# A change to a kernel

A Trainium2 kernel in Tile for eight cores. Each change is traced through the code before it is run; then its result is given, and at the end why.

## The inputs

From the reference program:

~~~python
D_MODEL = 1024
BATCH = 1
SEQ = 512
DEPTH = 1
D_MIX = D_MODEL
CONV_W = D_MIX // 4
LRU_W = (D_MIX - CONV_W) // 2
GLA_V = D_MIX - CONV_W - LRU_W
CONV_K = 31
LRU_CONV_K = 4
LRU_BLOCKS = 6
LRU_BW = LRU_W // LRU_BLOCKS
LRU_C = 8.0
GLA_HEADS = 4
GLA_DV = GLA_V // GLA_HEADS
GLA_DK = GLA_DV // 2
GLA_RANK = 16
GLA_TAU = 16.0
GLA_CHUNK = 64
IN_WIDTH = 2 * CONV_W + 2 * LRU_W + 2 * GLA_HEADS * GLA_DK + GLA_V + GLA_RANK + GLA_V
N_GROUPS = 4
EXPERTS_PER_GROUP = 4
TOP_K = 2
D_EXPERT = D_MODEL // 2
EPS = 1e-6
kernel_name = "hybrid_conv_rglru_gla_hmoe_adaln"
~~~

The reference program's inputs, by name, type and shape, before any split over the cores:

~~~text
x: bfloat16 [1, 512, 1024]
c: bfloat16 [1, 1024]
w_ada: bfloat16 [1, 1024, 6144]
b_ada: bfloat16 [1, 6144]
g_mix: bfloat16 [1, 1024]
w_in: bfloat16 [1, 1024, 2448]
conv_dw_w: bfloat16 [1, 31, 256]
conv_dw_b: bfloat16 [1, 256]
conv_ln_g: bfloat16 [1, 256]
conv_ln_b: bfloat16 [1, 256]
lru_conv_w: bfloat16 [1, 4, 384]
lru_conv_b: bfloat16 [1, 384]
lru_w_a: bfloat16 [1, 6, 64, 64]
lru_b_a: bfloat16 [1, 384]
lru_w_i: bfloat16 [1, 6, 64, 64]
lru_b_i: bfloat16 [1, 384]
lru_lam: bfloat16 [1, 384]
gla_w_gate: bfloat16 [1, 16, 192]
gla_b_gate: bfloat16 [1, 192]
gla_norm_g: bfloat16 [1, 384]
w_out: bfloat16 [1, 1024, 1024]
g_ffn: bfloat16 [1, 1024]
w_route_group: bfloat16 [1, 1024, 4]
b_route_group: bfloat16 [1, 4]
w_route_expert: bfloat16 [1, 4, 1024, 4]
b_route_expert: bfloat16 [1, 4, 4]
w_gate: bfloat16 [1, 4, 4, 1024, 512]
w_up: bfloat16 [1, 4, 4, 1024, 512]
w_down: bfloat16 [1, 4, 4, 512, 1024]
g_final: bfloat16 [1024]
~~~

## The kernel

This version passes the check below.

~~~python
from contextlib import ExitStack
import ml_dtypes
import numpy as np
from concourse import bass, mybir
from concourse.expressions import smin
BF = mybir.dt.bfloat16
F32 = mybir.dt.float32
F16 = mybir.dt.float16
ACT = mybir.ActivationFunctionType
ALU = mybir.AluOpType
AX = mybir.AxisListType
ET = mybir.EngineType
A8 = ("core_a", "core_b", "hbm")
RG = [list(range(8))]
EPS = 1e-6
NLE = "natural_log_exp_and_others"
EXO = "exp_and_others"
def input_shard_spec():
    exp = (None, ("core_a", "core_b"), "hbm", None, None)
    return {
        "w_ada": (None, A8, None),
        "c": (None, A8),
        "w_gate": exp,
        "w_up": exp,
        "w_down": exp,
    }
def _consts():
    p = np.arange(128)
    ident = (p[:, None] == p[None, :]).astype(np.float32)
    upper = (p[:, None] < p[None, :]).astype(np.float32)
    iota = np.broadcast_to(p[None, :], (128, 128)).astype(np.float32)
    tri = (p[:, None] <= p[None, :]).astype(np.float32)
    chm = ((p[:, None] % 32) == np.arange(32)[None, :]).astype(np.float32)
    sel = np.zeros((128, 4, 64), np.float32)
    for a in range(4):
        for q in range(128):
            sel[q, a, a * 16 + q % 16] = 1.0
    pair = (p[:, None] // 32 == p[None, :] // 32).astype(np.float32)
    rest = np.concatenate([upper, iota, tri, chm, sel.reshape(128, 256), pair], axis=1)
    return ident.astype(ml_dtypes.bfloat16), rest.astype(ml_dtypes.bfloat16)
def kernel(tc, ins, outs):
    nc = tc.nc
    V, S, G, T, SP = nc.vector, nc.scalar, nc.gpsimd, nc.tensor, nc.sync
    out = outs[0]
    c_id, c_rest = _consts()
    ident_d = nc.inline_tensor(c_id, name="kc_ident")
    rest_d = nc.inline_tensor(c_rest, name="kc_rest")
    def act(o, i, f, **kw):
        return S.activation(out=o, in_=i, func=f, **kw)
    def ts(eng, o, i, s1, s2, op0, op1=None, **kw):
        if op1 is None:
            return eng.tensor_scalar(out=o, in0=i, scalar1=s1, scalar2=None, op0=op0, **kw)
        return eng.tensor_scalar(out=o, in0=i, scalar1=s1, scalar2=s2, op0=op0, op1=op1, **kw)
    def stt(o, i, s, i1, op0, op1, **kw):
        return V.scalar_tensor_tensor(out=o, in0=i, scalar=s, in1=i1, op0=op0, op1=op1, **kw)
    def tt(eng, o, a, b, op):
        return eng.tensor_tensor(out=o, in0=a, in1=b, op=op)
    def exchange(o, i, stream=None, **kw):
        with tc.collective(replica_groups=RG, shared_outs=[o], sems=1, stream=stream) as cc:
            (sem,) = cc.sems
            inc = cc.remote_dma_broadcast_einops(o, i, remote_sem=sem, **kw)
            cc.wait_inc(sem, inc, acquire=[o])
    A2A = dict(rearrange="R (a p) S f -> S (R p) a f", sizes=dict(p=16))
    es = ExitStack()
    with es:
        sb = es.enter_context(tc.sbuf_pool(name="sb", bufs=1))
        es.enter_context(tc.manual_schedule(engines={ET.PE, ET.Activation, ET.DVE, ET.SP, ET.Pool}))
        def tl(shape, dt, name):
            return sb.tile(shape, dt, name=name)
        es0 = ExitStack()
        p0 = es0.enter_context(tc.sbuf_pool(name="ph0", bufs=1))
        def t0(shape, dt, name):
            return p0.tile(shape, dt, name=name)
        ps1 = ExitStack()
        pp = ps1.enter_context(tc.psum_pool(name="pp1", bufs=1, reuse_waits="tile"))
        def pt(shape, dt, tag, bufs=1):
            return pp.tile(shape, dt, name=tag, tag=tag, bufs=bufs)
        ccol = tl([128, 1], BF, "ccol")
        G.dma_start(out=ccol[:], in_=ins["c"][0].rearrange("(p o) -> p o", o=1))
        S.preload_act_table_set(NLE)
        wa = tl([128, 6144], BF, "wa")
        wad = ins["w_ada"][0]
        ident = tl([128, 128], BF, "ident")
        S.dma_start(out=ident[:], in_=ident_d[:])
        x_sb = t0([128, 4, 1024], BF, "x_sb")
        xd = ins["x"][0]
        for j in range(2):
            SP.dma_start(out=wa[:, 1024 * j:1024 * j + 1024], in_=wad[:, 1024 * j:1024 * j + 1024])
        for a in range(4):
            SP.dma_start(out=x_sb[:, a, :], in_=xd[a * 128:(a + 1) * 128, :])
        rows2 = tl([56, 128], BF, "rows2")
        S.dma_start(out=rows2[0:48, :], in_=ins["b_ada"][0].rearrange("(j p) -> j p", p=128))
        S.dma_start(out=rows2[48:56, :], in_=ins["g_mix"][0].rearrange("(j p) -> j p", p=128))
        warm = tl([128, 512], BF, "warm")
        V.memset(warm[:], 0.0)
        kb = tl([128, 4], F32, "kb")
        for j, val in enumerate((1024 * EPS, 1e-18, 96 * EPS, EPS)):
            V.memset(kb[:, j:j + 1], val)
        onesf = tl([128, 128], F32, "onesf")
        V.memset(onesf[:], 1.0)
        onesb = tl([128, 128], BF, "onesb")
        V.memset(onesb[:], 1.0)
        wi = tl([128, 8, 432], BF, "wi")
        V.memset(wi[:, :, 240:256], 0.0)
        V.memset(wi[:, :, 176:192], 0.0)
        rows1 = tl([42, 64], BF, "rows1")
        V.memset(rows1[:], 0.0)
        wgz = tl([64, 48], BF, "wgz")
        V.memset(wgz[:], 0.0)
        def rsq(o, i, col, n):
            act(o, i, ACT.Ln, bias=kb[0:n, col:col + 1])
            act(o, o, ACT.Exp, scale=-0.5)
        def warmup(tag, n, bufs=1):
            pw_ = pt([128, 512], F32, tag, bufs)
            for j in range(n):
                T.matmul(pw_[:], warm[:, 0:128], warm[:], start=True, stop=True)
        warmup("pA", 9)
        bulk = []
        def load(o, i):
            d = SP.dma_start(out=o, in_=i)
            if len(bulk) >= 3:
                tc.add_manual_dep(d.ins, bulk[-3].ins.name,
                                  mybir.DependencyInfo(mybir.DependencyClass.Sync, mybir.DependencyReason.DATA),
                                  reason="bulk loads leave room for exchanges")
            bulk.append(d)
        gpid = G.partition_id()
        gblk = G.snap(smin(gpid, 5))
        ghead = G.snap(gpid // 2)
        G.dma_start(out=rows1[0:4, :], in_=ins["lru_conv_w"][0][:, bass.ds(gblk * 64, 64)])
        pid = SP.partition_id()
        blk = SP.snap(smin(pid, 5))
        head = SP.snap(pid // 2)
        wv = ins["w_in"][0].rearrange("(k p) c -> p k c", p=128)
        segs = [
            (0, 64, blk * 64 + 512), (64, 64, blk * 64 + 896),
            (256, 32, pid * 32), (288, 32, pid * 32 + 256), (320, 48, pid * 48 + 2064), (368, 16, None),
            (128, 48, head * 48 + 1280), (192, 48, head * 48 + 1472),
            (384, 48, pid * 48 + 1664),
        ]
        for o, w, src in segs:
            sl = slice(2048, 2064) if src is None else bass.ds(src, w)
            load(wi[:, :, o:o + w], wv[:, :, sl])
        lw = tl([64, 2, 64], BF, "lw")
        SP.dma_start(out=lw[:, 0, :], in_=ins["lru_w_a"][0][bass.ds(blk, 1), :, :].rearrange("b i j -> (b i) j"))
        SP.dma_start(out=lw[:, 1, :], in_=ins["lru_w_i"][0][bass.ds(blk, 1), :, :].rearrange("b i j -> (b i) j"))
        SP.dma_start(out=wgz[48:64, :], in_=ins["gla_w_gate"][0][:, bass.ds(head * 48, 48)])
        rows3 = tl([15, 128], BF, "rows3")
        SP.dma_start(out=rows3[12:15, :], in_=ins["gla_norm_g"][0].rearrange("(r a p) -> a r p", a=3, p=16))
        SP.dma_start(out=rows3[0:8, :], in_=ins["g_ffn"][0].rearrange("(j p) -> j p", p=128))
        SP.dma_start(out=rows3[8:10, :], in_=ins["conv_ln_g"][0].rearrange("(r a p) -> a r p", a=2, p=16))
        SP.dma_start(out=rows3[10:12, :], in_=ins["conv_ln_b"][0].rearrange("(r a p) -> a r p", a=2, p=16))
        rest = tl([128, 800], BF, "rest")
        SP.dma_start(out=rest[:], in_=rest_d[:])
        upper, iota, tri, chm = rest[:, 0:128], rest[:, 128:256], rest[:, 256:384], rest[:, 384:416]
        sel = rest[:, 416:672].rearrange("p (a m) -> p a m", a=4)
        pair = rest[:, 672:800]
        for j in range(2, 6):
            load(wa[:, 1024 * j:1024 * j + 1024], wad[:, 1024 * j:1024 * j + 1024])
        xo = tl([64, 1024], BF, "xo")
        load(xo[:], xd[bass.ds(pid * 64, 64), :])
        wr = tl([128, 8, 20], BF, "wr")
        load(wr[:, :, 0:4], ins["w_route_group"][0].rearrange("(k p) g -> p k g", p=128))
        for g in range(4):
            load(wr[:, :, 4 + 4 * g:8 + 4 * g],
                         ins["w_route_expert"][0, g].rearrange("(k p) e -> p k e", p=128))
        rb = tl([1, 20], BF, "rb")
        load(rb[:, 0:4], ins["b_route_group"][:, :])
        load(rb[:, 4:20], ins["b_route_expert"][:, :, :].rearrange("l g e -> l (g e)"))
        wo = tl([128, 9, 1024], BF, "wo")
        wod = ins["w_out"][0]
        for a in range(2):
            load(wo[:, a, :], wod[0:256, :].rearrange("(r a p) d -> a r p d", a=2, p=16)[a])
        for a in range(4):
            load(wo[0:96, 2 + a, :], wod[256:640, :].rearrange("(r a p) d -> a r p d", a=4, p=16)[a])
        for a in range(3):
            load(wo[:, 6 + a, :], wod[640:1024, :].rearrange("(r a p) d -> a r p d", a=3, p=16)[a])
        gfB = tl([64, 1024], BF, "gfB")
        load(gfB[:], ins["g_final"].rearrange("(o d) -> o d", o=1).to_broadcast([64, 1024]))
        wg = tl([128, 2, 8, 512], BF, "wg")
        wu = tl([128, 2, 8, 512], BF, "wu")
        wd = tl([128, 2, 4, 1024], BF, "wd")
        def load_expert(e):
            for w_, nm in ((wg, "w_gate"), (wu, "w_up")):
                for h in range(4):
                    load(w_[:, e, 2 * h:2 * h + 2, :],
                         ins[nm][0, 0, e].rearrange("(k p) f -> p k f", p=128)[:, 2 * h:2 * h + 2, :])
            for h in range(4):
                load(wd[:, e, h:h + 1, :],
                     ins["w_down"][0, 0, e].rearrange("(k p) f -> p k f", p=128)[:, h:h + 1, :])
        load_expert(0)
        cf = tl([128, 4], F32, "cf")
        cc2 = tl([128, 2], BF, "cc2")
        ts(V, cf[:, 0:1], ccol[:], -1.0, 80.0, ALU.mult, ALU.min)
        act(cf[:, 0:1], cf[:, 0:1], ACT.Exp)
        ts(V, cf[:, 1:2], cf[:, 0:1], 1.0, None, ALU.add)
        V.reciprocal(cf[:, 1:2], cf[:, 1:2])
        tt(V, cf[:, 2:3], cf[:, 1:2], ccol[:], ALU.mult)
        V.tensor_copy(cc2[:, 0:1], cf[:, 2:3])
        tt(V, cc2[:, 1:2], cf[:, 2:3], cc2[:, 0:1], ALU.subtract)
        identf = tl([128, 128], F32, "identf")
        part = tl([128, 48], F32, "part")
        pall1 = tl([128, 8, 16], F32, "pall1")
        pall2 = tl([128, 8, 32], F32, "pall2")
        modc = tl([128, 48], F32, "modc")
        pm = pt([128, 16, 2], F32, "pB")
        for j in range(16):
            T.matmul(pm[:, j, :], wa[:, j * 128:(j + 1) * 128], cc2[:], start=True, stop=True)
        warmup("pA", 3)
        V.tensor_reduce(out=part[:, 0:16], in_=pm[:], axis=AX.X, op=ALU.add)
        exchange(pall1[:], part[:, 0:16], stream="m1", repeat="R p f -> S p R f")
        cols2 = tl([128, 56], F32, "cols2")
        pc2 = pt([128, 56], BF, "pB")
        T.transpose(pc2[:], rows2[:], ident[0:56, 0:56])
        warmup("pA", 5)
        for j, nm in enumerate(["lru_conv_b", "lru_b_a", "lru_b_i", "lru_lam"]):
            G.dma_start(out=rows1[4 + j:5 + j, :], in_=ins[nm][:, bass.ds(gblk * 64, 64)])
        G.dma_start(out=rows1[8:9, 0:48], in_=ins["gla_b_gate"][:, bass.ds(ghead * 48, 48)])
        G.dma_start(out=rows1[9:10, 0:48], in_=ins["gla_norm_g"][:, bass.ds(gpid * 48, 48)])
        G.dma_start(out=rows1[10:41, 0:32], in_=ins["conv_dw_w"][0][:, bass.ds(gpid * 32, 32)])
        G.dma_start(out=rows1[41:42, 0:32], in_=ins["conv_dw_b"][:, bass.ds(gpid * 32, 32)])
        ss = tl([128, 4], F32, "ss")
        rinv = tl([128, 4], F32, "rinv")
        junk = t0([128, 1024], BF, "junk")
        junk2 = t0([128, 1024], BF, "junk2")
        dg = t0([128, 2, 4, 128], BF, "dg")
        def sqsum(eng, a):
            if eng is V:
                stt(junk2[:], x_sb[:, a, :], 1.0, x_sb[:, a, :], ALU.mult, ALU.mult, accum_out=ss[:, a:a + 1])
            else:
                act(junk[:], x_sb[:, a, :], ACT.Square, accum_out=ss[:, a:a + 1])
        def diags(b):
            for a in range(b, b + 2):
                stt(dg[:, 1, a, :], ident[:], rinv[:, a:a + 1], dg[:, 0, a, :], ALU.mult, ALU.subtract)
        sqsum(S, 0)
        sqsum(V, 1)
        sqsum(S, 2)
        V.tensor_copy(cols2[:], pc2[:])
        sqsum(V, 3)
        rsq(rinv[:, 0:2], ss[:, 0:2], 0, 128)
        for a in range(2):
            act(dg[:, 0, a, :], ident[:], ACT.Copy, scale=rinv[:, a:a + 1])
        rsq(rinv[:, 2:4], ss[:, 2:4], 0, 128)
        for a in range(2, 4):
            act(dg[:, 0, a, :], ident[:], ACT.Copy, scale=rinv[:, a:a + 1])
        diags(0)
        s1 = tl([128, 8], F32, "s1")
        V.tensor_reduce(out=modc[:, 0:16], in_=pall1[:].rearrange("p r f -> p f r"), axis=AX.X, op=ALU.add)
        tt(V, modc[:, 0:16], modc[:, 0:16], cols2[:, 0:16], ALU.add)
        stt(s1[:], modc[:, 8:16], 1.0, cols2[:, 48:56], ALU.add, ALU.mult)
        ts(V, s1[:], s1[:], 32.0, None, ALU.mult)
        diags(2)
        def xn_part(px, k, a):
            for j in range(2):
                T.matmul(px[:, a * 128:(a + 1) * 128], x_sb[:, a, k * 128:(k + 1) * 128], dg[:, j, a, :],
                         start=j == 0, stop=j == 1)
        xns = [pt([128, 512], F32, "xn", 4) for k in range(4)]
        xns += [pt([128, 512], F32, "pC"), pt([128, 512], F32, "pV")]
        for k in range(6):
            for a in range(2):
                xn_part(xns[k], k, a)
        for k in range(6):
            for a in range(2, 4):
                xn_part(xns[k], k, a)
        pc1 = pt([64, 42], BF, "pA")
        T.transpose(pc1[:], rows1[:], ident[0:42, 0:42])
        def xnorm(k):
            px = pt([128, 512], F32, "xn", 4)
            for a in range(4):
                xn_part(px, k, a)
            return px
        cols1 = tl([64, 42], F32, "cols1")
        pairf = tl([128, 128], F32, "pairf")
        upf = tl([128, 128], F32, "upf")
        hf = [t0([128, 512], F32, f"hf{i}") for i in range(4)]
        hh = tl([128, 8, 512], BF, "hh")
        hl = tl([128, 8, 512], BF, "hl")
        lruw = tl([64, 2, 64], F32, "lruw")
        wgf = tl([64, 48], F32, "wgf")
        hb = tl([128, 1], F32, "hb")
        sp4 = tl([64, 8], F32, "sp4")
        wcol = tl([128, 8], F32, "wcol")
        wdg = tl([128, 8, 32], F16, "wdg")
        def params():
            ts(V, hb[0:64, :], cols1[:, 5:6], 0.5, None, ALU.mult)
            ts(V, hb[64:128, :], cols1[:, 6:7], 0.5, None, ALU.mult)
            act(sp4[:, 0:1], cols1[:, 7:8], ACT.Abs)
            act(sp4[:, 1:2], sp4[:, 0:1], ACT.Exp, scale=-1.0)
            act(sp4[:, 2:3], sp4[:, 1:2], ACT.Ln, bias=1.0)
            ts(V, sp4[:, 3:4], cols1[:, 7:8], -1.0, 0.0, ALU.mult, ALU.max)
        def params2():
            tt(V, sp4[:, 3:4], sp4[:, 3:4], sp4[:, 2:3], ALU.add)
            ts(V, sp4[:, 7:8], cols1[:, 8:9], -1.0, None, ALU.mult)
            ts(V, sp4[:, 4:5], sp4[:, 3:4], 4.0, None, ALU.mult)
            ts(V, sp4[:, 5:6], sp4[:, 3:4], -4.0, None, ALU.mult)
            ts(V, sp4[:, 6:7], sp4[:, 3:4], -8.0, None, ALU.mult)
        def proj(dst, c0, k):
            for j, hx in enumerate((hh, hl)):
                T.matmul(dst[:], wi[:, k, c0:c0 + 128], hx[:, k, :], start=k == 0 and j == 0, stop=k == 7 and j == 1)
        LAG = 3
        for k in range(8):
            t = hf[k % 4]
            act(t[:], xns[k][:], ACT.Identity, scale=s1[:, k:k + 1], bias=modc[:, k:k + 1])
            (G if k % 4 else V).tensor_copy(hh[:, k, :], t[:])
            tt(V, hl[:, k, :], t[:], hh[:, k, :], ALU.subtract)
            if k + 6 < 8:
                xns.append(xnorm(k + 6))
            if k == 0:
                act(cols1[:], pc1[:], ACT.Copy)
                G.tensor_copy(identf[:], ident[:])
                pA = pt([128, 512], F32, "pA")
                pB = pt([128, 512], F32, "pB")
            if k == 4:
                pC = pt([128, 512], F32, "pC")
                pV = pt([128, 4, 48], F32, "pV")
            proj(pA, 0, k)
            if k >= 4:
                proj(pC, 256, k - 4)
        params()
        S.preload_act_table_set(EXO)
        G.tensor_copy(lruw[:], lw[:])
        G.tensor_copy(wgf[:], wgz[:])
        es0.close()
        es1 = ExitStack()
        p1 = es1.enter_context(tc.sbuf_pool(name="ph1", bufs=1, reuse_waits="tile"))
        def t1(shape, dt, name):
            return p1.tile(shape, dt, name=name)
        u4 = t1([128, 544], F16, "u4")
        G.memset(u4[:], 0.0)
        xb = t1([64, 512], F32, "xb")
        xb2 = t1([128, 512], F32, "xb2")
        ysq = t1([64, 512], F32, "ysq")
        qg = t1([64, 512], F32, "qg")
        ga = t1([48, 512], F32, "ga")
        gst = t1([48, 512], F32, "gst")
        def conv4(j):
            d = 3 - j
            stt(xb[:, d:512], pA[0:64, 0:512 - d], cols1[:, j:j + 1], xb[:, d:512], ALU.mult, ALU.add)
        def projv(a):
            for k in range(8):
                for j, hx in enumerate((hh, hl)):
                    T.matmul(pV[:, a, :], hx[:, k, a * 128:(a + 1) * 128], wi[:, k, 384:432],
                             start=k == 0 and j == 0, stop=k == 7 and j == 1)
        for k in range(4, 8):
            proj(pC, 256, k)
        for k in range(2):
            proj(pB, 128, k)
        act(xb[:], pA[0:64, :], ACT.Identity, scale=cols1[:, 3:4], bias=cols1[:, 4:5])
        for j in range(3):
            conv4(j)
        params2()
        act(qg[:], pC[64:128, :], ACT.Copy)
        tC = t1([112, 512], F32, "tC")
        act(tC[:], pC[0:112, :], ACT.Tanh, scale=0.5)
        act(ysq[:], pA[64:128, :], ACT.Square, scale=(0.7978845608028654 * 0.044715) ** 0.5)
        stt(ysq[:], ysq[:], 0.7978845608028654, pA[64:128, :], ALU.add, ALU.mult)
        G.tensor_copy(xb2[64:128, :], xb[:])
        G.memset(wcol[96:128, 7:8], 0.0)
        for i in range(4):
            n = 8 if i < 3 else 7
            ts(G, wcol[32 * i:32 * i + 32, 0:n],
               cols1[0:32, 10 + i:10 + i + 4 * (n - 1) + 1:4], 0.5, None, ALU.mult)
        for g in range(8):
            ts(G, wdg[:, g, :], chm, wcol[:, g:g + 1], None, ALU.mult)
        yth = ysq
        act(yth[:], ysq[:], ACT.Tanh)
        pR = pt([128, 512], F32, "xn", 4)
        T.matmul(pR[:], lruw[:].rearrange("p g c -> p (g c)"), xb[:], start=True, stop=True)
        pG = pt([48, 512], F32, "xn", 4)
        T.matmul(pG[:], wgf[:], qg[:], start=True, stop=True)
        stt(u4[0:32, 30:542], tC[32:64, :], 1.0, pC[0:32, :], ALU.add, ALU.mult)
        for i in range(1, 4):
            V.tensor_copy(u4[32 * i:32 * i + 32, 30 - i:542 - i], u4[0:32, 30:542])
        thr = t1([128, 512], F32, "thr")
        act(thr[:], pR[:], ACT.Tanh, scale=0.5, bias=hb[:])
        tv = t1([64, 512], F32, "tv")
        act(tv[:], thr[0:64, :], ACT.Tanh, scale=sp4[:, 4:5], bias=sp4[:, 4:5])
        av = t1([64, 512], F32, "av")
        act(av[:], thr[0:64, :], ACT.Exp, scale=sp4[:, 5:6], bias=sp4[:, 5:6])
        S.preload_act_table_set(NLE)
        ts(V, gst[:], pG[:], cols1[0:48, 8:9], 0.0, ALU.add, ALU.min)
        stt(ga[:], gst[:], 2.0, pG[:], ALU.mult, ALU.subtract)
        act(ga[:], ga[:], ACT.Exp, bias=sp4[0:48, 7:8])
        act(ga[:], ga[:], ACT.Ln, bias=1.0)
        for k in range(2, 4):
            proj(pB, 128, k)
        pcv = pt([32, 512], F32, "xn", 4)
        for g in range(8):
            T.matmul(pcv[:], wdg[:, g, :], u4[:, 4 * g:4 * g + 512], start=g == 0, stop=g == 7)
        for k in range(4, 8):
            proj(pB, 128, k)
        m1 = t1([64, 512], F32, "m1")
        tt(V, m1[:], av[:], av[:], ALU.mult)
        stt(m1[:], m1[:], 1.0, tv[:], ALU.add, ALU.mult)
        yv = ysq
        stt(yv[:], yth[:], 1.0, pA[64:128, :], ALU.add, ALU.mult)
        ixb = t1([64, 512], F32, "ixb")
        stt(ixb[:], thr[64:128, :], 1.0, xb2[64:128, :], ALU.add, ALU.mult)
        act(m1[:], m1[:], ACT.Ln, bias=kb[0:64, 1:2])
        act(m1[:], m1[:], ACT.Exp, scale=0.5)
        msgC = t1([32, 512], F32, "msgC")
        act(msgC[:], pcv[:], ACT.Identity, bias=cols1[0:32, 41:42])
        rcs = t1([128, 2, 2, 64], F32, "rcs")
        rc = rcs[:, 0]
        exchange(rc, msgC[:].rearrange("q (s t) -> q s t", s=8), stream="c", **A2A)
        gB = gst
        V.tensor_tensor_scan(out=gB[:], data0=gst[:], data1=ga[:], initial=0.0, op0=ALU.add, op1=ALU.subtract)
        mid = gB[:, 63:448:128]
        gd = t1([48, 4, 128], F32, "gd")
        tt(V, gd[:], gB[:].rearrange("p (n c) -> p n c", c=128), mid.unsqueeze(2).to_broadcast([48, 4, 128]), ALU.subtract)
        gf = t1([48, 3], F32, "gf")
        tt(V, gf[:], gB[:, 191:448:128], gB[:, 63:320:128], ALU.subtract)
        gd2 = gd[:].rearrange("p n c -> p (n c)")
        gc = ga
        act(gc[:], gd2, ACT.Exp, scale=1.0 / 16.0)
        gr = t1([48, 512], F32, "gr")
        act(gr[:], gd2, ACT.Exp, scale=-1.0 / 16.0)
        act(gf[:], gf[:], ACT.Exp, scale=1.0 / 16.0)
        tt(V, m1[:], m1[:], ixb[:], ALU.mult)
        qin = ga
        stt(qin[:], pB[0:48, :], 48.0 ** -0.5, gc[:], ALU.mult, ALU.mult)
        kin = gr
        tt(V, kin[:], pB[64:112, :], gr[:], ALU.mult)
        for a in range(4):
            projv(a)
        psc = pt([128, 4, 128], F32, "xn", 4)
        pkt = pt([128, 4, 48], F32, "xn", 4)
        for n in range(4):
            sl = slice(128 * n, 128 * n + 128)
            T.matmul(psc[:, n, :], kin[:, sl], qin[:, sl], start=True, stop=True)
        for n in range(3):
            T.transpose(pkt[:, n, :], kin[:, 128 * n:128 * n + 128], identf[0:48, 0:48])
        hv = m1
        V.tensor_tensor_scan(out=hv[:], data0=av[:], data1=m1[:], initial=0.0, op0=ALU.mult, op1=ALU.add)
        vt = t1([128, 4, 48], F32, "vt")
        act(vt[:], pV[:], ACT.Copy)
        sc = t1([128, 4, 128], F32, "sc")
        tt(V, sc[:], psc[:], tri.unsqueeze(1).to_broadcast([128, 4, 128]), ALU.mult)
        pm2 = pt([128, 32, 2], F32, "xn", 4)
        def modulate(j0, j1):
            for j in range(j0, j1):
                T.matmul(pm2[:, j, :], wa[:, (16 + j) * 128:(17 + j) * 128], cc2[:], start=True, stop=True)
        act(rcs[:, 1], rc, ACT.Square)
        kt = t1([128, 3, 48], F32, "kt")
        act(kt[:], pkt[:, 0:3, :], ACT.Copy)
        pln = pt([128, 2, 64], F32, "xn", 4)
        for a in range(2):
            T.matmul(pln[:], onesf[:], rcs[:, :, a, :], start=a == 0, stop=a == 1)
        pkv = pt([48, 3, 48], F32, "pB")
        for n in range(3):
            T.matmul(pkv[:, n, :], kt[:, n, :], vt[:, n, :], start=True, stop=True)
        kvg = t1([48, 3, 48], F32, "kvg")
        tt(V, kvg[:], pkv[:], gf[:].unsqueeze(2).to_broadcast([48, 3, 48]), ALU.mult)
        for n in range(1, 3):
            stt(kvg[:, n, :], kvg[:, n - 1, :], gf[:, n:n + 1], kvg[:, n, :], ALU.mult, ALU.add)
        msgL = t1([64, 512], F32, "msgL")
        stt(msgL[:], hv[:], 0.25, yv[:], ALU.mult, ALU.mult)
        rL = t1([128, 4, 64], F32, "rL")
        mu = t1([128, 64], F32, "mu")
        ts(V, mu[:], pln[:, 0, :], 1.0 / 256, None, ALU.mult)
        var = t1([128, 64], F32, "var")
        tt(V, var[:], mu[:], mu[:], ALU.mult)
        stt(var[:], pln[:, 1, :], 1.0 / 256, var[:], ALU.mult, ALU.subtract)
        rsq(var[:], var[:], 3, 128)
        tt(V, rc, rc, mu[:].unsqueeze(1).to_broadcast([128, 2, 64]), ALU.subtract)
        exchange(rL[:], msgL[:].rearrange("q (s t) -> q s t", s=8), stream="l", **A2A)
        ogv = t1([48, 512], F32, "ogv")
        stt(ogv[:], tC[64:112, :], 1.0, pC[64:112, :], ALU.add, ALU.mult)
        rO = t1([128, 3, 64], F32, "rO")
        exchange(rO[:], ogv[:].rearrange("q (s t) -> q s t", s=8), stream="o", **A2A)
        po = pt([48, 512], F32, "xn", 4)
        for n in range(4):
            T.matmul(po[:, 128 * n:128 * n + 128], vt[:, n, :], sc[:, n, :], start=n == 0, stop=False)
        for n in range(1, 4):
            sl = slice(128 * n, 128 * n + 128)
            T.matmul(po[:, sl], kvg[:, n - 1, :], qin[:, sl], start=False, stop=n == 3)
        msgG = t1([48, 512], F32, "msgG")
        act(msgG[:], po[:], ACT.Copy)
        rG = t1([128, 3, 64], F32, "rG")
        exchange(rG[:], msgG[:].rearrange("q (s t) -> q s t", s=8), stream="g", **A2A)
        G.tensor_copy(pairf[:], pair)
        G.tensor_copy(upf[:], upper)
        ones16 = tl([128, 128], F16, "ones16")
        G.memset(ones16[:], 1.0)
        wrf = tl([128, 8, 20], F32, "wrf")
        G.tensor_copy(wrf[:], wr[:])
        rbf = tl([1, 20], F32, "rbf")
        G.tensor_copy(rbf[:], rb[:])
        pc3 = pt([128, 15], BF, "pV")
        T.transpose(pc3[:], rows3[:], ident[0:15, 0:15])
        cols3 = tl([128, 15], F32, "cols3")
        act(cols3[:, 0:12], pc3[:, 0:12], ACT.Copy)
        act(cols3[:, 12:15], pc3[:, 12:15], ACT.Copy, scale=0.5 * 96.0 ** 0.5)
        pxo = pt([128, 8, 64], BF, "pC")
        for k in range(8):
            T.transpose(pxo[:, k, :], xo[:, k * 128:(k + 1) * 128], ident[0:64, 0:64])
        xoT = t1([128, 8, 64], BF, "xoT")
        act(xoT[:], pxo[:], ACT.Copy)
        def split(n, nm):
            hi = tl([128, n, 64], F16, nm + "h")
            lo = tl([128, n, 64], F16, nm + "l")
            return hi, lo
        mxC, mxL, mxG = split(2, "mxC"), split(4, "mxL"), split(3, "mxG")
        def split_into(m, src):
            act(m[0][:], src, ACT.Copy)
            tt(V, m[1][:], src, m[0][:], ALU.subtract)
        tt(V, rc, rc, var[:].unsqueeze(1).to_broadcast([128, 2, 64]), ALU.mult)
        for a in range(2):
            ts(V, rc[:, a, :], rc[:, a, :], cols3[:, 8 + a:9 + a], cols3[:, 10 + a:11 + a], ALU.mult, ALU.add)
        lth = t1([128, 2, 64], F32, "lth")
        ts(V, lth[:], rc, -1.0, 40.0, ALU.mult, ALU.min)
        act(lth[:], lth[:], ACT.Exp)
        act(lth[:], lth[:], ACT.Ln, bias=1.0)
        act(lth[:], lth[:], ACT.Exp, scale=-1.0)
        tt(V, lth[:], lth[:], rc, ALU.mult)
        split_into(mxC, lth[:])
        modulate(0, 32)
        V.tensor_reduce(out=part[:, 16:48], in_=pm2[:], axis=AX.X, op=ALU.add)
        exchange(pall2[:], part[:, 16:48], stream="m2", repeat="R p f -> S p R f")
        pX = [pt([128, 4, 64], F32, "pA"), pt([128, 4, 64], F32, "pV")]
        x1T = tl([128, 8, 64], F32, "x1T")
        x1b = t1([128, 8, 64], BF, "x1b")
        def oproj(chunks, first, last, js=range(8)):
            for j in js:
                for i, (m, a, w, n) in enumerate(chunks):
                    T.matmul(pX[j // 4][:, j % 4, :], wo[0:n, w, j * 128:(j + 1) * 128], m[0:n, a, :],
                             start=first and i == 0 and j % 4 == 0, stop=last and i == len(chunks) - 1 and j % 4 == 3)
        def parts(m, n, w0, rows=128):
            return [(m[v], a, w0 + a, rows) for v in range(2) for a in range(n)]
        split_into(mxL, rL[:])
        oproj(parts(mxL, 4, 2, 96), True, False, range(4))
        gsq = t1([128, 3, 64], F32, "gsq")
        act(gsq[:], rG[:], ACT.Square)
        for a in range(3):
            stt(rG[:, a, :], rG[:, a, :], cols3[:, 12 + a:13 + a], rO[:, a, :], ALU.mult, ALU.mult)
        gs1 = t1([128, 64], F32, "gs1")
        V.tensor_reduce(out=gs1[:], in_=gsq[:].rearrange("p a t -> p t a"), axis=AX.X, op=ALU.add)
        pgs = pt([128, 64], F32, "xn", 4)
        T.matmul(pgs[:], pairf[:], gs1[:], start=True, stop=True)
        oproj(parts(mxL, 4, 2, 96), True, False, range(4, 8))
        gri = t1([128, 64], F32, "gri")
        rsq(gri[:], pgs[:], 2, 128)
        tt(V, rG[:], rG[:], gri[:].unsqueeze(1).to_broadcast([128, 3, 64]), ALU.mult)
        split_into(mxG, rG[:])
        oproj(parts(mxC, 2, 0), False, False)
        load_expert(1)
        V.tensor_reduce(out=modc[:, 16:48], in_=pall2[:].rearrange("p r f -> p f r"), axis=AX.X, op=ALU.add)
        tt(V, modc[:, 16:48], modc[:, 16:48], cols2[:, 16:48], ALU.add)
        gt1, sh2, sc2, gt2 = modc[:, 16:24], modc[:, 24:32], modc[:, 32:40], modc[:, 40:48]
        s2 = tl([128, 8], F32, "s2")
        stt(s2[:], sc2, 1.0, cols3[:, 0:8], ALU.add, ALU.mult)
        ts(V, s2[:], s2[:], 32.0, None, ALU.mult)
        wrs = tl([128, 8, 20], F32, "wrs")
        tt(V, wrs[:], wrf[:], s2[:].unsqueeze(2).to_broadcast([128, 8, 20]), ALU.mult)
        lbt = t1([128, 8, 20], F32, "lbt")
        tt(V, lbt[:], wrf[:], sh2.unsqueeze(2).to_broadcast([128, 8, 20]), ALU.mult)
        lbs = t1([128, 20], F32, "lbs")
        V.tensor_reduce(out=lbs[:], in_=lbt[:].rearrange("p k e -> p e k"), axis=AX.X, op=ALU.add)
        oproj(parts(mxG, 3, 6), False, True)
        plb = pt([64, 20], F32, "pC")
        T.matmul(plb[:], onesf[:, 0:64], lbs[:], start=True, stop=False)
        T.matmul(plb[:], onesf[0:1, 0:64], rbf[:], start=False, stop=True)
        lbB = tl([64, 20], F32, "lbB")
        act(lbB[:], plb[:], ACT.Copy)
        for j in range(8):
            stt(x1T[:, j, :], pX[j // 4][:, j % 4, :], gt1[:, j:j + 1], xoT[:, j, :], ALU.mult, ALU.add)
        gdg = tl([128, 8, 128], F16, "gdg")
        tt(G, gdg[:], ident[:].unsqueeze(1).to_broadcast([128, 8, 128]),
           gt2.unsqueeze(2).to_broadcast([128, 8, 128]), ALU.mult)
        sqx = t1([128, 8, 64], BF, "sqx")
        for h in range(2):
            act(sqx[:, 4 * h:4 * h + 4, :], x1T[:, 4 * h:4 * h + 4, :], ACT.Square)
        act(x1b[:], x1T[:], ACT.Copy)
        pss = pt([64, 1], F32, "xn", 4)
        for k in range(8):
            T.matmul(pss[:], sqx[:, k, :], onesb[:, 0:1], start=k == 0, stop=k == 7)
        plg = pt([64, 20], F32, "xn", 4)
        for k in range(8):
            T.matmul(plg[:], x1T[:, k, :], wrs[:, k, :], start=k == 0, stop=k == 7)
        pxb = pt([64, 1024], BF, "xn", 4)
        for k in range(8):
            T.transpose(pxb[:, k * 128:(k + 1) * 128], x1b[:, k, :], ident[:])
        ri2 = tl([64, 1], F32, "ri2")
        rsq(ri2[:], pss[:], 0, 64)
        lg = tl([64, 20], F32, "lg")
        stt(lg[:], plg[:], ri2[:], lbB[:], ALU.mult, ALU.add)
        xnb = [tl([64, 512], BF, f"xnb{h}") for h in range(2)]
        xall = [tl([128, 4, 512], BF, f"xall{h}") for h in range(2)]
        r = tl([64, 64], F32, "r")
        gmx, gs_, tot, ws_ = r[:, 0:1], r[:, 1:2], r[:, 2:3], r[:, 3:4]
        gd_, neg, top, lm, dl, we = r[:, 4:8], r[:, 8:12], r[:, 12:20], r[:, 20:36], r[:, 36:52], lg[:, 4:20]
        V.tensor_reduce(out=gmx, in_=lg[:, 0:4], axis=AX.X, op=ALU.max)
        ts(V, neg, lg[:, 0:4], gmx, -1e30, ALU.is_lt, ALU.mult)
        tt(V, lm.rearrange("p (g e) -> p g e", g=4), lg[:, 4:20].rearrange("p (g e) -> p g e", g=4),
           neg.unsqueeze(2).to_broadcast([64, 4, 4]), ALU.add)
        V.max(out=top, in_=lm)
        ts(V, dl, lm, top[:, 0:1], -80.0, ALU.subtract, ALU.max)
        ts(V, gd_, lg[:, 0:4], gmx, None, ALU.subtract)
        act(dl, dl, ACT.Exp)
        act(gd_, gd_, ACT.Exp, accum_out=gs_)
        act(xnb[0][:], pxb[:, 0:512], ACT.Copy, scale=ri2[:])
        stt(we, lm, top[:, 1:2], dl, ALU.is_ge, ALU.mult, accum_out=ws_)
        tt(V, tot, ws_, gs_, ALU.mult)
        V.reciprocal(tot, tot)
        comb = tl([64, 16], F32, "comb")
        ts(V, comb[:], we, tot, None, ALU.mult)
        act(xnb[1][:], pxb[:, 512:1024], ACT.Copy, scale=ri2[:])
        ps1.close()
        es1.close()
        ps2 = ExitStack()
        pp = ps2.enter_context(tc.psum_pool(name="pp2", bufs=1, reuse_waits="tile"))
        p2 = es.enter_context(tc.sbuf_pool(name="ph2", bufs=1, reuse_waits="tile"))
        def t2(shape, dt, name):
            return p2.tile(shape, dt, name=name)
        def share(h):
            exchange(xall[h][:], xnb[h][:], stream=f"x{h}", repeat="R (a p) f -> S (R p) a f", sizes=dict(p=16))
        cw = tl([128, 4, 2], F32, "cw")
        share(0)
        exchange(cw[:], comb[:], stream="w", rearrange="R (a p) (S e) -> S (R p) a e", sizes=dict(p=16))
        share(1)
        S.preload_act_table_set("silu_and_others")
        g2B = tl([128, 1024], F32, "g2B")
        for h in range(2):
            pgb = pt([128, 512], F32, "ph", 3)
            T.matmul(pgb[:], ones16[:], gdg[:, 4 * h:4 * h + 4, :].rearrange("p k c -> p (k c)"), start=True, stop=True)
            act(g2B[:, h * 512:(h + 1) * 512], pgb[:], ACT.Copy)
        pf = [pt([64, 512], F32, f"pf{h}") for h in range(2)]
        for k in range(8):
            T.matmul(pf[k // 4][:, (k % 4) * 128:(k % 4) * 128 + 128], x1T[:, k, :], identf[:],
                     start=k % 4 == 0, stop=False)
        warmup("ph", 3, 3)
        mkb = tl([128, 4, 2], BF, "mkb")
        ts(V, mkb[:], cw[:], 0.0, None, ALU.is_gt)
        mk = tl([128, 4, 2], F32, "mk")
        V.tensor_copy(mk[:], mkb[:])
        ppos = pt([128, 4, 2], F32, "ps", 1)
        T.matmul(ppos[:], upper, mkb[:], start=True, stop=False)
        for a in range(3):
            T.matmul(ppos[:, a + 1:4, :], onesb[:], mkb[:, a:a + 1, :].to_broadcast([128, 3 - a, 2]), start=False, stop=a == 2)
        warmup("ph", 4, 3)
        pos = tl([128, 4, 2], F32, "pos")
        V.tensor_copy(pos[:], ppos[:])
        cwb = tl([128, 4, 2], BF, "cwb")
        G.tensor_copy(cwb[:], cw[:])
        P = t2([128, 4, 2, 128], BF, "P")
        for a in range(4):
            for e in range(2):
                ts(V, P[:, a, e, :], iota, pos[:, a, e:e + 1], mk[:, a, e:e + 1], ALU.is_equal, ALU.mult)
        hs = t2([128, 8, 256], BF, "hs")
        for k in range(8):
            ph = pt([128, 256], F32, "ph", 3)
            for a in range(4):
                T.matmul(ph[:], xall[k // 4][:, a, (k % 4) * 128:(k % 4) * 128 + 128], P[:, a, :, :].rearrange("p e s -> p (e s)"),
                         start=a == 0, stop=a == 3)
            if k % 2:
                act(hs[:, k, :], ph[:], ACT.Identity, scale=s2[:, k:k + 1], bias=sh2[:, k:k + 1])
            else:
                ts(V, hs[:, k, :], ph[:], s2[:, k:k + 1], sh2[:, k:k + 1], ALU.mult, ALU.add)
        pw = pt([128, 2], F32, "ps", 1)
        for e in range(2):
            for a in range(4):
                T.matmul(pw[:, e:e + 1], P[:, a, e, :], cwb[:, a, e:e + 1], start=a == 0, stop=a == 3)
        ws = tl([128, 2], F32, "ws")
        V.tensor_copy(ws[:], pw[:])
        ys = t2([128, 2, 1024], BF, "ys")
        PT = t2([128, 2, 4, 128], BF, "PT")
        def down(e):
            for h in range(2):
                sl = slice(h * 512, (h + 1) * 512)
                py = pt([128, 512], F32, "ph", 3)
                for m in range(4):
                    T.matmul(py[:], hid[e][:, m, :], wd[:, e, m, sl], start=m == 0, stop=m == 3)
                stt(ys[:, e, sl], py[:], ws[:, e:e + 1], g2B[:, sl], ALU.mult, ALU.mult)
        hid = []
        for e in range(2):
            pg = pt([128, 4, 128], F32, "pg")
            pu = pt([128, 4, 128], F32, "pu")
            for w_, dst in ((wg, pg), (wu, pu)):
                for m in range(4):
                    for k in range(8):
                        T.matmul(dst[:, m, :], w_[:, e, k, m * 128:(m + 1) * 128], hs[:, k, e * 128:(e + 1) * 128],
                                 start=k == 0, stop=k == 7)
                if e and w_ is wg:
                    down(0)
            sg = t2([128, 4, 128], F32, f"sg{e}")
            act(sg[:], pg[:], ACT.Silu)
            hd = t2([128, 4, 128], BF, f"hid{e}")
            tt(V, hd[:], sg[:], pu[:], ALU.mult)
            hid.append(hd)
            ppt = pt([128, 4, 128], BF, "ps", 1)
            for a in range(4):
                T.transpose(ppt[:, a, :], P[:, a, e, :], ident[:])
            act(PT[:, e, :, :], ppt[:], ACT.Copy)
        down(1)
        S.preload_act_table_set(NLE)
        gfF = t2([64, 1024], F32, "gfF")
        G.tensor_scalar(out=gfF[:], in0=gfB[:], scalar1=32.0, scalar2=None, op0=ALU.mult)
        ss3 = tl([64, 4], F32, "ss3")
        junk3 = t2([64, 512], BF, "junk3")
        rvs = []
        for h in range(2):
            sl = slice(h * 512, h * 512 + 512)
            ysb = t2([128, 4, 512], BF, f"ysb{h}")
            for a in range(4):
                psy = pt([128, 512], F32, ("pg", "pu", "ph", "ph")[a], (1, 1, 3, 3)[a])
                for e in range(2):
                    T.matmul(psy[:], PT[:, e, a, :], ys[:, e, sl], start=e == 0, stop=e == 1)
                if a % 2:
                    act(ysb[:, a, :], psy[:], ACT.Copy)
                else:
                    V.tensor_copy(ysb[:, a, :], psy[:])
            rv = t2([128, 4, 512], BF, f"rv{h}")
            exchange(rv[:], ysb[:], stream=f"y{h}", rearrange="R (S p) a f -> S (R p) a f", sizes=dict(p=16))
            rvs.append(rv)
        xg = [t2([64, 512], F32, f"xg{h}") for h in range(2)]
        for h in range(2):
            for a in range(4):
                T.matmul(pf[h][:], sel[:, a, :], rvs[h][:, a, :], start=False, stop=a == 3)
            act(junk3[:], pf[h][:], ACT.Square, accum_out=ss3[:, h:h + 1])
            if h:
                tt(V, ss3[:, 2:3], ss3[:, 0:1], ss3[:, 1:2], ALU.add)
                rsq(ss3[:, 3:4], ss3[:, 2:3], 0, 64)
            tt(V, xg[h][:], pf[h][:], gfF[:, h * 512:h * 512 + 512], ALU.mult)
        for h in range(2):
            sl = slice(h * 512, h * 512 + 512)
            res = t2([64, 512], BF, f"res{h}")
            if h:
                ts(V, res[:], xg[h][:], ss3[:, 3:4], None, ALU.mult)
            else:
                act(res[:], xg[h][:], ACT.Copy, scale=ss3[:, 3:4])
            fo = t2([64, 8, 512], BF, f"fo{h}")
            exchange(fo[:], res[:], stream=f"f{h}", repeat="R p f -> S p R f")
            SP.dma_start(out=out[0][:, sl].rearrange("(r p) f -> p r f", p=64), in_=fo[:])
        ps2.close()
~~~

## The check

Each version is built for the chip and then run in the instruction-level simulator with its race detector on. The run must end, and the outputs must be finite and agree with the reference within bounds. A version can fail by a data race, a semaphore race, a deadlock, NaN or inf, wrong values, a read of memory that it has not written, or a refusal by the build. The simulator fills memory that was never written with NaN and refuses most reads of bytes that still belong to an earlier tile. Tile gives a tile its slot at its first write; tiles of one tag take their slots in the order in which the code first writes them, while other ready work may be reordered; a deadlock over slots is found when the kernel is built. The race detector takes semaphore waits and drains, with what follows from them, as order. Queue order serves between TensorE's matmuls and transposes, except in the row-tile case below; on another engine it does not order a compute instruction's write after an earlier compute instruction's read, whatever the distance. It also counts as data races, when nothing orders them, two engines on one PSUM bank and 32-partition quadrant, reads included; two matmuls from different row tiles of one tiling mode into one bank and quadrant; and two Pool instructions in which different Q7 cores both read or both write the same 16 partitions, the cores being counted from each operand's start partition. A wait on an engine's compute instruction covers its earlier compute instructions. Most reads of SBUF or PSUM bytes last written under another tensor's name are refused, padding included.

## Change 1, to the kernel above

~~~diff
--- before.py
+++ after.py
@@ -563,28 +563,31 @@
         act(lbB[:], plb[:], ACT.Copy)
         for j in range(8):
             stt(x1T[:, j, :], pX[j // 4][:, j % 4, :], gt1[:, j:j + 1], xoT[:, j, :], ALU.mult, ALU.add)
-        gdg = tl([128, 8, 128], F16, "gdg")
-        tt(G, gdg[:], ident[:].unsqueeze(1).to_broadcast([128, 8, 128]),
-           gt2.unsqueeze(2).to_broadcast([128, 8, 128]), ALU.mult)
         sqx = t1([128, 8, 64], BF, "sqx")
+        pxb = [pt([64, 512], BF, "xn", 4) for h in range(2)]
+        pss = pt([64, 1], F32, "xn", 4)
+        xnb = [tl([64, 512], BF, f"xnb{h}") for h in range(2)]
+        xall = [tl([128, 4, 512], BF, f"xall{h}") for h in range(2)]
+        def share(h):
+            exchange(xall[h][:], xnb[h][:], stream=f"x{h}", repeat="R (a p) f -> S (R p) a f", sizes=dict(p=16))
         for h in range(2):
-            act(sqx[:, 4 * h:4 * h + 4, :], x1T[:, 4 * h:4 * h + 4, :], ACT.Square)
-        act(x1b[:], x1T[:], ACT.Copy)
-        pss = pt([64, 1], F32, "xn", 4)
-        for k in range(8):
-            T.matmul(pss[:], sqx[:, k, :], onesb[:, 0:1], start=k == 0, stop=k == 7)
+            sl = slice(4 * h, 4 * h + 4)
+            act(x1b[:, sl, :], x1T[:, sl, :], ACT.Copy)
+            act(sqx[:, sl, :], x1T[:, sl, :], ACT.Square)
+            for k in range(4):
+                T.transpose(pxb[h][:, k * 128:(k + 1) * 128], x1b[:, 4 * h + k, :], ident[:])
+            for k in range(4 * h, 4 * h + 4):
+                T.matmul(pss[:], sqx[:, k, :], onesb[:, 0:1], start=k == 0, stop=k == 7)
+            V.tensor_copy(xnb[h][:], pxb[h][:])
+            share(h)
         plg = pt([64, 20], F32, "xn", 4)
         for k in range(8):
             T.matmul(plg[:], x1T[:, k, :], wrs[:, k, :], start=k == 0, stop=k == 7)
-        pxb = pt([64, 1024], BF, "xn", 4)
-        for k in range(8):
-            T.transpose(pxb[:, k * 128:(k + 1) * 128], x1b[:, k, :], ident[:])
-        ri2 = tl([64, 1], F32, "ri2")
-        rsq(ri2[:], pss[:], 0, 64)
+        comb = tl([64, 8, 3], F32, "comb")
+        ri2 = comb[:, 0, 2:3]
+        rsq(ri2, pss[:], 0, 64)
         lg = tl([64, 20], F32, "lg")
-        stt(lg[:], plg[:], ri2[:], lbB[:], ALU.mult, ALU.add)
-        xnb = [tl([64, 512], BF, f"xnb{h}") for h in range(2)]
-        xall = [tl([128, 4, 512], BF, f"xall{h}") for h in range(2)]
+        stt(lg[:], plg[:], ri2, lbB[:], ALU.mult, ALU.add)
         r = tl([64, 64], F32, "r")
         gmx, gs_, tot, ws_ = r[:, 0:1], r[:, 1:2], r[:, 2:3], r[:, 3:4]
         gd_, neg, top, lm, dl, we = r[:, 4:8], r[:, 8:12], r[:, 12:20], r[:, 20:36], r[:, 36:52], lg[:, 4:20]
@@ -597,13 +600,11 @@
         ts(V, gd_, lg[:, 0:4], gmx, None, ALU.subtract)
         act(dl, dl, ACT.Exp)
         act(gd_, gd_, ACT.Exp, accum_out=gs_)
-        act(xnb[0][:], pxb[:, 0:512], ACT.Copy, scale=ri2[:])
+        act(comb[:, 1:8, 2:3], ri2.unsqueeze(1).to_broadcast([64, 7, 1]), ACT.Copy)
         stt(we, lm, top[:, 1:2], dl, ALU.is_ge, ALU.mult, accum_out=ws_)
         tt(V, tot, ws_, gs_, ALU.mult)
         V.reciprocal(tot, tot)
-        comb = tl([64, 16], F32, "comb")
-        ts(V, comb[:], we, tot, None, ALU.mult)
-        act(xnb[1][:], pxb[:, 512:1024], ACT.Copy, scale=ri2[:])
+        ts(V, comb[:, :, 0:2], we.rearrange("p (s e) -> p s e", e=2), tot, None, ALU.mult)
         ps1.close()
         es1.close()
         ps2 = ExitStack()
@@ -611,12 +612,11 @@
         p2 = es.enter_context(tc.sbuf_pool(name="ph2", bufs=1, reuse_waits="tile"))
         def t2(shape, dt, name):
             return p2.tile(shape, dt, name=name)
-        def share(h):
-            exchange(xall[h][:], xnb[h][:], stream=f"x{h}", repeat="R (a p) f -> S (R p) a f", sizes=dict(p=16))
-        cw = tl([128, 4, 2], F32, "cw")
-        share(0)
-        exchange(cw[:], comb[:], stream="w", rearrange="R (a p) (S e) -> S (R p) a e", sizes=dict(p=16))
-        share(1)
+        cw = tl([128, 4, 3], F32, "cw")
+        exchange(cw[:], comb[:].rearrange("p s e -> p (s e)"), stream="w", rearrange="R (a p) (S e) -> S (R p) a e", sizes=dict(p=16))
+        gdg = tl([128, 8, 128], F16, "gdg")
+        tt(G, gdg[:], ident[:].unsqueeze(1).to_broadcast([128, 8, 128]),
+           gt2.unsqueeze(2).to_broadcast([128, 8, 128]), ALU.mult)
         S.preload_act_table_set("silu_and_others")
         g2B = tl([128, 1024], F32, "g2B")
         for h in range(2):
@@ -629,9 +629,11 @@
                      start=k % 4 == 0, stop=False)
         warmup("ph", 3, 3)
         mkb = tl([128, 4, 2], BF, "mkb")
-        ts(V, mkb[:], cw[:], 0.0, None, ALU.is_gt)
+        ts(V, mkb[:], cw[:, :, 0:2], 0.0, None, ALU.is_gt)
         mk = tl([128, 4, 2], F32, "mk")
         V.tensor_copy(mk[:], mkb[:])
+        mri = tl([128, 4, 2], F32, "mri")
+        tt(V, mri[:], mkb[:], cw[:, :, 2:3].to_broadcast([128, 4, 2]), ALU.mult)
         ppos = pt([128, 4, 2], F32, "ps", 1)
         T.matmul(ppos[:], upper, mkb[:], start=True, stop=False)
         for a in range(3):
@@ -640,27 +642,25 @@
         pos = tl([128, 4, 2], F32, "pos")
         V.tensor_copy(pos[:], ppos[:])
         cwb = tl([128, 4, 2], BF, "cwb")
-        G.tensor_copy(cwb[:], cw[:])
+        G.tensor_copy(cwb[:], cw[:, :, 0:2])
+        Pg = t2([128, 4, 2, 128], BF, "Pg")
         P = t2([128, 4, 2, 128], BF, "P")
-        for a in range(4):
-            for e in range(2):
-                ts(V, P[:, a, e, :], iota, pos[:, a, e:e + 1], mk[:, a, e:e + 1], ALU.is_equal, ALU.mult)
+        def slots(dst, wt):
+            for a in range(4):
+                for e in range(2):
+                    ts(V, dst[:, a, e, :], iota, pos[:, a, e:e + 1], wt[:, a, e:e + 1], ALU.is_equal, ALU.mult)
+        slots(Pg, mri)
         hs = t2([128, 8, 256], BF, "hs")
         for k in range(8):
             ph = pt([128, 256], F32, "ph", 3)
             for a in range(4):
-                T.matmul(ph[:], xall[k // 4][:, a, (k % 4) * 128:(k % 4) * 128 + 128], P[:, a, :, :].rearrange("p e s -> p (e s)"),
+                T.matmul(ph[:], xall[k // 4][:, a, (k % 4) * 128:(k % 4) * 128 + 128], Pg[:, a, :, :].rearrange("p e s -> p (e s)"),
                          start=a == 0, stop=a == 3)
             if k % 2:
                 act(hs[:, k, :], ph[:], ACT.Identity, scale=s2[:, k:k + 1], bias=sh2[:, k:k + 1])
             else:
                 ts(V, hs[:, k, :], ph[:], s2[:, k:k + 1], sh2[:, k:k + 1], ALU.mult, ALU.add)
-        pw = pt([128, 2], F32, "ps", 1)
-        for e in range(2):
-            for a in range(4):
-                T.matmul(pw[:, e:e + 1], P[:, a, e, :], cwb[:, a, e:e + 1], start=a == 0, stop=a == 3)
-        ws = tl([128, 2], F32, "ws")
-        V.tensor_copy(ws[:], pw[:])
+        slots(P, mk)
         ys = t2([128, 2, 1024], BF, "ys")
         PT = t2([128, 2, 4, 128], BF, "PT")
         def down(e):
@@ -686,6 +686,13 @@
             hd = t2([128, 4, 128], BF, f"hid{e}")
             tt(V, hd[:], sg[:], pu[:], ALU.mult)
             hid.append(hd)
+            if not e:
+                pw = pt([128, 2], F32, "ps", 1)
+                for i in range(2):
+                    for a in range(4):
+                        T.matmul(pw[:, i:i + 1], P[:, a, i, :], cwb[:, a, i:i + 1], start=a == 0, stop=a == 3)
+                ws = tl([128, 2], F32, "ws")
+                V.tensor_copy(ws[:], pw[:])
             ppt = pt([128, 4, 128], BF, "ps", 1)
             for a in range(4):
                 T.transpose(ppt[:, a, :], P[:, a, e, :], ident[:])
~~~

### Trace

1. The diff, hunk by hunk.
 - Hunk 1: `gdg` leaves. `pxb` becomes two [64,512] BF tiles on tag "xn". `pss`, `xnb`, `xall` and `share` move up. Per half: `x1b`, `sqx`, 4 transposes, 4 `pss` matmuls, a V copy to `xnb[h]`, `share(h)`. `comb` becomes [64,8,3] and `ri2` is its cell (0,2).
 - Hunk 2: the two scaled `xnb` activations go, an ACT broadcast fills `comb[:, 1:8, 2:3]`, and `comb[:, :, 0:2]` takes the weights.
 - Hunk 3: `cw` becomes [128,4,3], its exchange has 24 columns, and `gdg` reappears after it on Pool.
 - Hunk 4: `mkb` reads `cw[:, :, 0:2]`; new `mri`.
 - Hunk 5: new `Pg`, `slots` called twice, the gather uses `Pg`, and `pw`/`ws` leave.
 - Hunk 6: `pw`/`ws` return inside the expert loop at e=0, tag "ps".

2. Tag "xn" has 4 slots. First writes in code order are `pxb[0]` (transposes h=0), `pss` (k=0), `pxb[1]` (transposes h=1), `plg`. Could a fourth live tile lack a slot? Earlier holders each have a reader placed before: `po` by `act(msgG[:], po[:], ACT.Copy)`, `pm2` by the reduce into `part`, `pgs` by `rsq(gri[:], ...)`. Those readers wait on nothing later than themselves. The four new tiles take four slots, and no fifth "xn" tile follows, so no cycle over slots arises.

3. `pss` stays open across foreign transposes. Trips: k=0 start, k=1..3 add; four transposes to `pxb[1]`; k=4..6 add; k=7 stops. Does a transpose clear the bits of `pss`? The Trainium skill's PSUM page confines the clear to the 2 KiB bank of the output, and a PSUM tile is padded to a bank. `pxb[1]` is another slot, so the running sum survives. All these operands start at partition 0 with K=128, so one row tile serves throughout.

4. PSUM readers: `V.tensor_copy(xnb[h][:], pxb[h][:])` starts after the four transposes into that bank, by a tracked dependency. Meanwhile TensorE writes `pss`, `pxb[1]` or `plg`, all different banks. ACT reads `pss` only in `rsq`, after k=7. Each transpose run is 128 contiguous BF columns on a 4-byte boundary, and V reads BF legally.

5. Who writes `x1b` and `sqx`? Half 0 takes `x1T` j=0..3, half 1 j=4..7, both after the eight `stt` writes. The transposes read indices 4h..4h+3, exactly the written half; `sqx` indices match too. Nothing is left unwritten.

6. Early `share`: may a peer's write to `xall[h]` land on memory still in use? `xall` comes from `sb` with bufs=1 under its own name, not from the "ph1" space, and nothing earlier uses it. `xnb` is also in `sb`, so closing `es1` does not affect it. Streams x0, x1, w run in the same order on every core, each fed by earlier work, so no mutual wait is formed.

7. `comb` coverage: cell (0,2) by `rsq`; (1..7,2) by `ri2.unsqueeze(1).to_broadcast([64, 7, 1])`, shape [64,7,1] against the output's [64,7,1]; (0..7, 0..1) by the final `ts`, 16 values viewed as 8 by 2. All 24 columns are written before the exchange reads them, and the in-place Ln then Exp on `ri2` is tracked. `lg` uses `ri2` as a [64,1] F32 scalar from partition 0, a legal operand.

8. Exchange shape: "R (a p) (S e)" with p=16 gives a=4; 24 columns over S=8 give e=3. Core S receives weights 2S, 2S+1 and the token's `ri2`. The destination is (R p)=128, a=4, e=3, equal to `cw`. Its (R p, a) token order equals that of `xall`, so scale and token meet on one partition.

9. Values: `xnb` is now the raw `x1b`. The gather multiplies by `Pg` = (iota == pos) * mkb * `ri2`, so `ph` holds x·ri2 in FP32, as before up to one BF rounding of `ri2` in place of one of `xnb`. That is about 2^-9 relative. Does the router change? It takes `plg` and FP32 `ri2`, so selection does not move. `P` with `mk` remains 0/1 for `pw` and for `PT`, so the output weights are not scaled twice.

10. Hunk 4 operands: `mri` is a V tensor_tensor with BF and broadcast F32 inputs, both from partition 0, so no quadrant mismatch. `cwb` on Pool reads SBUF with a stride of 3 elements, legal. The moved `gdg` reads `ident` and `gt2`, both long complete, and is written before `pgb`.

11. Tag "ps", one slot: `ppos`, `pw` (e=0), `ppt` e=0, `ppt` e=1. `pw` waits for `pos`, done. `ppt` waits for the `ws` copy on V, which follows `hd`, which needs `sg` and `pu`; both come from matmuls queued before `pw`. No cycle. `down(0)` runs at e=1 after `w_ is wg`, so the name `ws` is bound and written by then. In `pw`, column 1's start clears bits only after column 0 has finished.

12. Space: `Pg` adds 2048 B to "ph2".
 - The large `sb` tiles total about 140,220 B and small ones under 1 KiB.
 - "ph2" comes to 62,464 + 2,048 = 64,512 B.
 - The sum is near 205.7 kB against about 208 KiB, over 7 kB free.
 - The smaller "ph1" and "ph0" do not set the peak.

13. Weighing: no step leaves a fault open. The riskiest new access is the early remote write into `xall`, closed by its allocation as `tl(...)` in `sb`; next is the `pss` group split around transposes, closed by separate banks. The residual doubt is rounding and unseen exchange internals. The forecast is that this version passes.

Verdict before the run: it passes the check (chance of passing: 84 in 100).

### Result

The version passed the check.

## Why change 1 passed

A near version read memory that it had not written, or went out of bounds:

~~~text
concourse.bass_interp.WorkerFailure: Worker process crashed during simulation: 1 (exit code 1), 2 (exit code 1), 3 (exit code 1), 4 (exit code 1), 5 (exit code 1), 6 (exit code 1), 7 (exit code 1), 8 (exit code 1)
Worker 1 raised RuntimeError: Attempt to read data for sbuf tensor PT_1181 (id: 130) accessed memory that's potentially conflicting with
- dg_278 (line 73, id: 41)
- gst_464 (line 326, id: 64)
(The other workers' errors are in this exception's `rai
~~~

From that version to this one:

~~~diff
--- before.py
+++ after.py
@@ -689,7 +689,7 @@
             if not e:
                 pw = pt([128, 2], F32, "ps", 1)
-                for e in range(2):
+                for i in range(2):
                     for a in range(4):
-                        T.matmul(pw[:, e:e + 1], P[:, a, e, :], cwb[:, a, e:e + 1], start=a == 0, stop=a == 3)
+                        T.matmul(pw[:, i:i + 1], P[:, a, i, :], cwb[:, a, i:i + 1], start=a == 0, stop=a == 3)
                 ws = tl([128, 2], F32, "ws")
                 V.tensor_copy(ws[:], pw[:])
~~~

The easiest place to break is the moved `pw` block, because it now runs inside `for e in range(2)` at e=0, ahead of code that still needs that `e`. The line that keeps it right is `for i in range(2):`, with `P[:, a, i, :]` and `cwb[:, a, i:i + 1]`. After it, `e` is still 0, so `T.transpose(ppt[:, a, :], P[:, a, e, :], ident[:])` and `act(PT[:, e, :, :], ppt[:], ACT.Copy)` fill `PT[:, 0]`. The second trip fills `PT[:, 1]`.

The near version wrote `for e in range(2):` there. Python leaves `e` at 1 after that inner loop, so the first trip transposes `P[:, a, 1, :]` into `PT[:, 1]`. The second trip writes `PT[:, 1]` again, and `PT[:, 0]` is never written. The later `T.matmul(psy[:], PT[:, e, a, :], ys[:, e, sl], ...)` reads e=0 first; it is the only reader of `PT`, so the refused read is its read of `PT[:, 0]`. The message names `PT` over bytes of `dg` and `gst`, tiles of the earlier "ph0" and "ph1" pools.

The deciding rules are Python's loop scoping in the code and the check's refusal of bytes last written under another name.

The trace in hindsight. The forecast was right. Step 11 came nearest: it follows `pw`, `ws` and `ppt` through the one "ps" slot and is correct. It does not test whether the nested loop rebinds `e` before `PT` is written, which is where the near version broke. Recounting `sb` and "ph2" without padding gives 205,166 B, so step 12's margin of over 7 kB stands. Step 2's list leaves out `pln`, whose readers also come earlier. The pass settles, for the simulator, the residual doubt of step 13 over rounding and exchange internals. How the change behaves on a chip is not run.

To carry over. When a block with its own loop is moved into another loop, check that its index does not reuse the outer name that later lines use. Then list which slices of each output tile every outer trip really writes.
